# A change to a kernel

A Trainium2 kernel in raw Bass. Each change is traced through the code before it is run; then its result is given, and at the end why.

## The inputs

From the reference program:

~~~python
D_MODEL = 1024
BATCH = 1
SEQ = 256
DEPTH = 2
N_HEADS = 16
HEAD_DIM = D_MODEL // N_HEADS
MOBA_BLOCK = 256
MOBA_TOPK = 3
Q_CHUNK = 32
ROPE_THETA = 10000.0
RWKV_HEAD = 64
RWKV_HEADS = D_MODEL // RWKV_HEAD
DECAY_LORA = 64
AAA_LORA = 64
GATE_LORA = 128
LNX_EPS = 64e-5
D_FF = ((8 * D_MODEL // 3 + 127) // 128) * 128
CONV_WIDTH = 3
N_MIXERS = 2
N_ATTN_LAYERS = (DEPTH + N_MIXERS - 1) // N_MIXERS
N_RWKV_LAYERS = DEPTH // N_MIXERS
RMS_EPS = 1e-6
_first_inputs = first_inputs
_narrow_inputs = first_inputs
CHUNK = 64
Q_BLOCK = 128
D_MIX = D_MODEL
LRU_WIDTH = D_MIX // 2
LRU_BLOCKS = 8
LRU_BLOCK_W = LRU_WIDTH // LRU_BLOCKS
CONV_W = 4
RG_C = 8.0
ATTN_WIDTH = D_MIX - LRU_WIDTH
DIFF_HEADS = 4
DIFF_VDIM = ATTN_WIDTH // DIFF_HEADS
DIFF_DH = DIFF_VDIM // 2
D_IN = 2 * LRU_WIDTH + 3 * ATTN_WIDTH
D_FF_2 = 3 * D_MODEL
N_EXPERTS = 8
TOP_K = 2
N_DENSE = (DEPTH + 1) // 2
N_MOE = DEPTH // 2
EPS = 1e-6
MAX_OFFSET_CHUNKS = 64
_drawn_inputs = setup_inputs
def setup_inputs(seed=0):
    out = dict(first_inputs(seed))
    for name, value in second_inputs(seed + 1).items():
        if name != "x":
            out[name + "_2"] = value
    return out
def setup_inputs(seed=0):
    import zlib
    import numpy as np
    out = dict(_drawn_inputs(seed))
    spreads = {}
    factors = {'ada_b_2': 8.0,
     'ln1_g_2': 8.0,
     'ln2_g_2': 8.0,
     'conv_b_2': 64.0,
     'gate_a_w_2': 64.0,
     'gate_a_b_2': 64.0,
     'gate_x_w_2': 48.984,
     'gate_x_b_2': 64.0,
     'lru_lambda_2': 63.072,
     'lam_q1_2': 8.0,
     'lam_k1_2': 8.0,
     'lam_q2_2': 8.0,
     'lam_k2_2': 8.0,
     'subln_g_2': 8.0,
     'moe_router_2': 3.509,
     'moe_w_gate_2': 3.381,
     'moe_w_up_2': 3.159,
     'moe_w_down_2': 3.151,
     'final_g_2': 8.39,
     'conv_w_2': 8.0}
    for name, (base, spread) in spreads.items():
        noise = np.random.default_rng([zlib.crc32(name.encode()), seed]).standard_normal(out[name].shape)
        drawn = base * np.exp(spread * noise) if base else spread * noise
        out[name] = __import__('jax').numpy.asarray(drawn.astype(out[name].dtype))
    for name, factor in factors.items():
        out[name] = (out[name] * factor).astype(out[name].dtype)
    return out
~~~

## The kernel

This version passes the check below. Parts that the changes do not touch are left out, as marked.

~~~python
from contextlib import ExitStack, contextmanager
import math
import numpy as np
import concourse.bass as bass
from concourse import mybir
# ... lines 6 to 11 stand in the diff
P = 128
T = 256
TT = T // P
D = 1024
KT = D // P
# ... lines 17 to 26 left out
DH = 64
CHUNKS = F2 // 512
EXPERT_BLOCKS = 6 * CHUNKS
CONST = {}
def const_table():
    cols, at = [], 0
    def add(name, a):
        nonlocal at
        CONST[name] = (at, a.shape[1])
        cols.append(a.astype(np.float32))
        at += a.shape[1]
    i = np.arange(P)
    row, col = i[:, None], i[None, :]
    add("ident", np.eye(P))
    add("rms_eps", np.full((P, 1), RMS_EPS))
    inv2 = np.float32(10000.0) ** (-np.arange(0, DH, 2, dtype=np.float32) / np.float32(DH))
    add("inv", np.tile(inv2.astype(np.float32)[:, None], (4, 1)))
    add("ones", np.ones((P, P)))
    rot = np.zeros((P, P))
# ... lines 46 to 49 left out
    inv = (1.0 / (np.float32(10000.0) ** (np.arange(0, DH, 2, dtype=np.float32) / np.float32(DH)))).astype(np.float32)
    ang = (np.arange(T, dtype=np.float32)[:, None] * inv[None, :]).astype(np.float32)
    ang = np.tile(ang.T, (4, 1))
    add("cos", np.cos(ang))
    add("sin", np.sin(ang))
    tri = np.where(col <= row, 0.0, -BIG)
    add("causal", np.concatenate([tri, np.zeros((P, P)), tri], 1))
    add("before", (row < col) * 1.0)
    add("iota", np.tile(col, (P, 1)))
    strict, incl = (row < col) * 1.0, (row <= col) * 1.0
    add("pairmask", np.concatenate([strict, incl, strict, incl], 1))
# ... lines 61 to 66 stand in the diff
def head_table():
    i = np.arange(P)
    pick = np.zeros((P, KT, HEADS))
# ... lines 70 to 72 left out
    spread = np.zeros((P, KT, P))
    spread[:HEADS] = pick.transpose(2, 1, 0)
    return np.ascontiguousarray(np.concatenate([pick.reshape(P, -1), spread.reshape(P, -1)], 1).astype(np.float32))
# ... lines 76 to 78 left out
VECTORS = [
# ... lines 80 to 125 left out
    for n, (name, at, rows, c) in enumerate(order):
# ... lines 127 to 133 left out
    for j, (kind, c, half) in enumerate(order):
# ... lines 135 to 146 left out
def vector_layout(inputs):
    rows = np.concatenate([np.asarray(inputs[name]).reshape(-1, P) for name, n in VECTORS])
# ... lines 149 to 151 left out
        self.sem, self.n = sem, 0
# ... lines 153 to 160 left out
def build(nc, a, out):
    with ExitStack() as ctx:
# ... lines 163 to 171 left out
        def open_joint():
            stack = ExitStack()
# ... lines 174 to 178 left out
        def sb(name, shape, dt=F32, stage=ctx):
            names[name] = names.get(name, 0) + 1
            if names[name] > 1:
                name = f"{name}_{names[name]}"
            return stage.enter_context(nc.sbuf_tensor(name, shape, dt))
        def sem(name):
            return ctx.enter_context(nc.semaphore(name))
        pb = [ctx.enter_context(nc.psum_tensor(f"bank{i}", [P, 512], F32)) for i in range(8)]
# ... lines 187 to 192 left out
        resid = sb("resid", [P, TT, D])
        xn = sb("xn", [P, TT, D])
        AT = sb("AT", [P, KT, T])
        stat = sb("stat", [P, 64])
        def const(name, lo=0, n=None):
            at, width = CONST[name]
            return cst[:, at + lo:at + lo + (width if n is None else n)]
# ... lines 200 to 214 left out
        normed = sem("normed")
# ... lines 216 to 220 left out
        ident = const("ident")
        first, ffn_plan = {}, {}
        moe_first = 0
        for (name, at, rows, c) in dense_order():
# ... lines 225 to 262 left out
        def feed(sp, upto=None):
# ... lines 264 to 304 left out
        class Norm:
# ... lines 306 to 330 left out
            def act_rows(self, act):
# ... lines 332 to 334 left out
                for t in range(TT):
                    bias = const("rms_eps")
                    for h, w in enumerate(self.halves[t]):
# ... lines 338 to 344 left out
                        if two and h == 0:
                            bias = stat[:, 4 + t:5 + t]
                            nc.scalar.activation(bias, stat[:, 2 * t:2 * t + 1], ACT.Identity, scale=1.0 / D,
                                                 bias=const("rms_eps")).then_inc(squares, 1)
# ... lines 349 to 374 left out
            def dve_rows(self, dve):
                for t in range(TT):
# ... lines 377 to 379 left out
                    for w in self.halves[t]:
                        nc.vector.tensor_scalar(xn[:, t, w], resid[:, t, w], root, None, ALU.mult).then_inc(normed, 1)
# ... lines 382 to 405 left out
            def pe(self, pe):
                done = self.normed
                for t in range(TT):
                    for w in self.halves[t]:
                        done += 1
                        pe.wait_ge(normed, done)
# ... lines 412 to 417 left out
        class TwoNorms(Norm):
# ... lines 419 to 428 left out
            def load(self, sp):
                sp.dma_start(self.final[:], a["norm_final"].rearrange("(a d) -> a d", a=1).broadcast_to([P, D])).then_inc(gain_in, 16)
            def added(self, dve, t, h):
# ... lines 432 to 435 left out
                nc.vector.tensor_tensor(xn[:, t, w], resid[:, t, w], self.final[:, w], ALU.mult).then_inc(normed, 1)
            def act_rows(self, act):
# ... lines 438 to 446 left out
                for t in range(TT):
                    for h in range(2):
# ... lines 449 to 457 left out
                        act.wait_ge(normed, self.weighed + 2 * t + h + 1)
                        square(t, h, xn, 10 + 2 * t + h)
                    act.wait_ge(normed, self.weighed + 2 * TT + t + 1)
# ... lines 461 to 467 left out
            def dve_rows(self, dve):
                col = lambda i, t: stat[:, i + t:i + t + 1]
                def first_root(t):
                    dve.wait_ge(rooted, self.rooted + 2 * t + 1)
                    dve_step.link(dve, nc.vector.reciprocal(col(6, t), col(6, t)))
                    nc.vector.scalar_tensor_tensor(col(16, t), col(6, t), 1.0 / D, col(6, t), ALU.mult, ALU.mult).then_inc(normed, 1)
                def second_root(t):
# ... lines 475 to 477 left out
                    for w in self.halves[t]:
                        nc.vector.tensor_scalar(xn[:, t, w], xn[:, t, w], col(18, t), None, ALU.mult).then_inc(normed, 1)
# ... lines 480 to 488 left out
        squares_made, roots_made, normed_made = [0], [0], [0]
# ... lines 490 to 581 left out
        C2 = float(np.round((TWO_PI - C1) * 2 ** 21) / 2 ** 21)
# ... lines 583 to 586 left out
        V = sb("Vr", [P, TT, D], stage=rwkv)
# ... lines 588 to 594 left out
        posb = sb("posb", [P, T], I32, stage=heads_stage)
        posq = sb("posq", [P, TT], I32, stage=heads_stage)
        fl = sb("fl", [P, 4, T], stage=heads_stage)
        cq = sb("cq", [P, TT], stage=heads_stage)
        lams = sb("lams", [P, 4, 2, DH], stage=heads_stage)
        dots = sb("dots", [P, 2, 2], stage=heads_stage)
        sp8 = sb("sp8", [P, 6, 8], stage=heads_stage)
        stages = open_joint()
        with ExitStack() as stage:
            x_in = sem("x_in")
            early_in = sem("early_in")
            norm = Norm(lambda f: v("norm_mix", f), turns=0, then=0, look=1, joined=False)
            no = norm.no
            ahead(SPLITS)
            with engine_programs() as block:
                @block.sync
                def _(sp):
                    sp.dma_start(cst[:, 0:EARLY], a["consts"][:, 0:EARLY]).then_inc(early_in, 16)
                    sp.dma_start(resid[:], a["x"][0].rearrange("(t p) d -> p t d", p=P)).then_inc(x_in, 16)
                    feed(sp, 3)
                    sp.dma_start(cst[:, EARLY:ROPE], a["consts"][:, EARLY:ROPE]).then_inc(cst_in, 16)
                    feed(sp, 5)
                    sp.dma_start(cst[:, ROPE:], a["consts"][:, ROPE:]).then_inc(cst_rest, 16)
                    feed(sp)
# ... lines 619 to 625 left out
                @block.scalar
                def _(act):
                    act.dma_start(vec[:], a["vectors"]).then_inc(setup_in, 16)
                    act.wait_ge(early_in, 16)
                    nc.scalar.activation(stat[:, 8:9], const("rms_eps"), ACT.Sqrt)
                    act.wait_ge(x_in, 16)
                    norm.act_rows(act)
                    act.wait_ge(setup_in, 16)
                    norm.act_columns(act)
                @block.tensor
                def _(pe):
# ... lines 637 to 645 left out
        Va = sb("V", [P, TT, D], stage=heads_stage)
# ... lines 647 to 658 left out
        with ExitStack() as stage:
# ... lines 660 to 666 left out
            st = sb("st", [P, 8, 2, 6], stage=stage)
# ... lines 668 to 678 left out
            with engine_programs() as block:
# ... lines 680 to 683 left out
                def _(pe):
                    def score(p):
# ... lines 686 to 688 left out
                        for lo, hi, keys in ((0, P, P), (P, 384, T)):
                            for i in range(2):
                                rows = slice(DH * i, DH * i + DH)
# ... lines 692 to 746 left out
                def _(act):
                    def exps(p):
                        act.wait_ge(maxed, p + 1)
                        for i in range(2):
                            for t, (lo, hi) in enumerate(spans):
                                nc.scalar.activation(S[:, p % 2, i, lo:hi], S[:, p % 2, i, lo:hi], ACT.Exp, scale=sc,
                                                     bias=st[:, p, i, t:t + 1], accum_out=st[:, p, i, 2 + t:3 + t]).then_inc(exped, 1)
# ... lines 754 to 798 left out
                def _(dve):
# ... lines 800 to 863 left out
                    def first_half(p):
# ... lines 865 to 877 left out
                        ts(st[:, p, :, 0:2], st[:, p, :, 0:2], -sc, None, ALU.mult).then_inc(maxed, 1)
# ... lines 879 to 947 left out
        def ffn(name, no, then, norm, conv=None, scale=None, finished=None):
# ... lines 949 to 960 left out
            with ExitStack() as stage:
# ... lines 962 to 971 left out
                with engine_programs() as block:
                    @block.sync
                    def _(sp):
# ... lines 975 to 977 left out
                        sp.dma_start(silu_c[:], a["c_2"].broadcast_to([P, D])).then_inc(c_in, 16)
# ... lines 979 to 1233 left out
        with ExitStack() as stage:
# ... lines 1235 to 1249 left out
            with engine_programs() as block:
# ... lines 1251 to 1368 left out
                def _(act):
                    for c in range(4):
                        at_round(act, numbers[0], c, mix[:, 0])
                    for q in range(12):
# ... lines 1373 to 1394 left out
                        if q == 7:
# ... lines 1396 to 1399 left out
                            nc.scalar.activation(fac[:], fac[:], ACT.Exp, scale=CD).then_inc(exps, 1)
                            act.wait_ge(exps, 1)
# ... lines 1402 to 1408 stand in the diff
        q_done, q_copied, off_done, off_copied = (sem(n) for n in ("q_done", "q_copied", "off_done", "off_copied"))
        solved, handed, o_done, o_read = ([sem(f"{n}{i}") for i in range(2)] for n in ("solved", "handed", "o_done", "o_read"))
        W_TOP, U_TOP, W_LOW, U_LOW = 1, 2, 3, 4
        tok_done, tok_copied, s_done, s_copied = (sem(n) for n in ("tok_done", "tok_copied", "s_done", "s_copied"))
        late_in = sem("late_in")
# ... lines 1414 to 1419 left out
        Y = xn
        with ExitStack() as stage:
            Q32 = 32
            AD = sb("AD", [P, 32, 256], stage=stage)
            XT = sb("XT", [P, 32, DH], stage=stage)
            BE = ring[:].rearrange("p r n -> p (r n)").rearrange("p (h n) -> p h n", h=32)
            cells = lambda z, at: z[:].rearrange("p a b -> p (a b)")[:, 1024 * at:1024 * at + 1024].rearrange("p (a b) -> p a b", b=Q32)
            N, Z, X, Q = cells(AT, 0), cells(AT, 1), cells(xn, 0), cells(xn, 1)
            W, U = (AT[:, 4 * i:4 * i + 4, :].rearrange("p k t -> p (k t)").rearrange("p (a f n) -> p a f n", a=2, f=8) for i in range(2))
# ... lines 1429 to 1449 left out
            def root_of(act, c):
                act.wait_ge(y_var, c + 1)
                nc.scalar.activation(per_head(1, c), per_head(1, c), ACT.Sqrt, scale=1.0 / DH, bias=const("lnx_eps")).then_inc(y_root, 1)
            def bonus_term(dve, c):
                dve.wait_ge(late_in, 32)
# ... lines 1455 to 1473 left out
            with engine_programs() as block:
                @block.sync
                def _(sp):
                    sp.wait_ge(be_done, 8)
                    sp.dma_start(lw, a["rwkv_lnx_w"][0:1, :].broadcast_to([P, D])).then_inc(late_in, 16)
                    sp.dma_start(lb, a["rwkv_lnx_b"][0:1, :].broadcast_to([P, D])).then_inc(late_in, 16)
                    for par in range(2):
                        sp.wait_ge(o_done[par], 1)
                    feed(sp, n0 + 2)
# ... lines 1483 to 1492 stand in the diff
                        for f in range(4 * g, 4 * g + 4):
# ... lines 1494 to 1593 left out
                    for c in range(2):
                        for j in range(16):
                            for p in range(2):
                                rows, below = slice(DH * p, DH * p + 32), slice(DH * p + 32, DH * p + 64)
# ... lines 1598 to 1601 left out
                    for c in range(2):
                        pe.wait_ge(q_copied, c + 1)
                        for j in range(16):
                            for p in range(2):
                                rows, below = slice(DH * p, DH * p + 32), slice(DH * p + 32, DH * p + 64)
# ... lines 1607 to 1661 left out
                def _(act):
# ... lines 1663 to 1698 left out
                    for c in range(2):
                        act.wait_ge(off_done, c + 1)
                        for p in range(2):
                            rows = slice(DH * p, DH * p + 32)
# ... lines 1703 to 1718 left out
                def _(dve):
# ... lines 1720 to 1722 left out
                    for j, i in enumerate(FIRST_BE):
                        dve.wait_ge(be_done, j + 1)
                        for par in range(2):
                            ins = tt(BE[:, be(0, par, 2 * i):be(0, par, 2 * i) + 2, :].rearrange("p h n -> p (h n)"),
                                     pb[2 * i + par][:], const("pairmask"), ALU.mult)
                        ins.then_inc(be_masked, 1)
                    dve.wait_ge(ad_read, 4)
                    dve.wait_ge(bonus_done, 1)
                    for b in range(4):
# ... lines 1732 to 1738 stand in the diff
                        L(tt(o, N[:, w:, j:w].broadcast_to([P, n, w]), Z[:, j:w, 0:w].broadcast_to([P, n, w]), ALU.mult))
                        L(tt(Z[:, w:, 0:w], Z[:, w:, 0:w], o, ALU.subtract))
                    dve.wait_ge(bonus_done, 2)
                    for b in (0, 2):
                        rows = slice(32 * b, 32 * b + 32)
                        ins = nc.vector.transpose(X[rows, :, :].rearrange("p h c -> p c h"), Z[rows, :, :].rearrange("p r c -> p c r"))
# ... lines 1745 to 1748 left out
                    for b in (1, 3, 0, 2):
                        rows, cols = slice(32 * b, 32 * b + 32), slice(32 * (b % 2), 32 * (b % 2) + 32)
                        ins = nc.vector.transpose(XT[rows, :, cols].rearrange("p h r -> p r h"), Z[rows, :, :])
# ... lines 1752 to 1755 left out
                    mask = const("pairmask", 0, 256).rearrange("p (a n) -> p a n", a=1).broadcast_to([P, 4, 256])
                    incl = const("pairmask", C, C).rearrange("p (a n) -> p a n", a=1).broadcast_to([P, 16, C])
# ... lines 1758 to 1797 left out
        with ExitStack() as stage:
# ... lines 1799 to 1802 left out
            with engine_programs() as block:
# ... lines 1804 to 1833 left out
                def _(pe):
                    for par in range(2):
                        pe.wait_ge(o_read[par], 2)
                    for t in range(TT):
                        pe.wait_ge(y_ready, t + 1)
                        for b in range(4):
                            for i in range(2):
                                f = 2 * b + i
                                ins = nc.tensor.transpose(pb[b][:, i * T + t * P:i * T + (t + 1) * P],
                                                          Y[:, t, f * P:(f + 1) * P], ident)
# ... lines 1844 to 1857 left out
        final_gain = sb("norm_final", [P, D], stage=final_stage)
        norm = TwoNorms(final_gain, gain_of(0, 0), shift(0, 0), turns=4, then=first["win0"], look=2)
# ... lines 1860 to 1866 stand in the diff
        lru_conv = sem("lru_conv")
        lru_gate = sem("lru_gate")
# ... lines 1869 to 1877 left out
        def mixer(l, no, then, norm):
# ... lines 1879 to 1882 left out
            with ExitStack() as stage:
                QK = sb(f"QK{l}", [P, 8, T], stage=stage)
                V = sb(f"V{l}", [P, TT, 512], stage=stage)
                xp = sb(f"xp{l}", [P, 4, T + 3], stage=stage)
# ... lines 1887 to 1890 left out
                e2, th = (xn[:, i, :].rearrange("p (f t) -> p f t", f=4) for i in range(2))
# ... lines 1892 to 1895 left out
                S = AT[:].rearrange("p k t -> p (k t)").rearrange("p (h c n) -> p h c n", h=2, c=2)
                st = sb(f"st{l}", [P, 4, 2, 3, TT], stage=stage)
# ... lines 1898 to 1905 left out
                with engine_programs() as block:
# ... lines 1907 to 1909 left out
                    @block.gpsimd
                    def _(pool):
# ... lines 1912 to 1920 stand in the diff
                                               a[name][l, par::2].rearrange("n h k -> h n k")).then_inc(lru_in, 16)
                    @block.tensor
                    def _(pe):
# ... lines 1924 to 1930 left out
                        def rotation(b):
# ... lines 1932 to 1934 left out
                            nc.tensor.matmul(pb[2][:], const("rot"), raw[:, b % 2, :], start=True, stop=True).then_inc(rot2, 1)
# ... lines 1936 to 1948 left out
                        def score(h):
# ... lines 1950 to 1952 left out
                            for t in range(TT):
                                for c in range(2):
                                    rows = slice(DH * c, DH * c + DH)
# ... lines 1956 to 2024 left out
                    def _(act):
# ... lines 2026 to 2041 left out
                        def exps(h):
                            act.wait_ge(d_maxed, 4 * l + h + 1)
                            for c in range(2):
                                for t in range(TT):
                                    w = slice(t * T, (t + 1) * T)
                                    nc.scalar.activation(S[:, h % 2, c, w], S[:, h % 2, c, w], ACT.Exp, scale=sc,
                                                         bias=st[:, h, c, 0, t:t + 1],
                                                         accum_out=st[:, h, c, 1, t:t + 1]).then_inc(d_exped, 1)
# ... lines 2050 to 2099 left out
                        nc.scalar.activation(ov[:], ov[:], ACT.Sqrt, scale=1.0 / P, bias=const("rms_eps")).then_inc(o_root, 1)
# ... lines 2101 to 2105 left out
                    def _(dve):
# ... lines 2107 to 2113 left out
                        def with_sin(b):
                            dve.wait_ge(rot2, 4 * l + b + 1)
                            L(nc.vector.tensor_tensor(three(rs[:, b % 2, :]), three(pb[2][:]), sin, ALU.mult))
                            to = (0, 4, 2, 6)[b]
                            nc.vector.tensor_tensor(QK[:, to:to + 2, :].rearrange("p f t -> p (f t)"), rc[:, b % 2, :],
# ... lines 2119 to 2125 stand in the diff
                            for ft in range(4):
                                w = v("conv_w_2", (l * 4 + 3 - i) * 4 + ft)
                                src, dst = xp[:, ft, 3 - i:3 - i + T], xc[:, ft, :]
# ... lines 2129 to 2136 left out
                        def first_half(h):
# ... lines 2138 to 2151 left out
                            nc.vector.tensor_scalar(st[:, h, :, 0, :], st[:, h, :, 0, :], -sc, None, ALU.mult).then_inc(d_maxed, 1)
# ... lines 2153 to 2213 left out
                        for c in range(2):
                            w = slice(2 * c, 2 * c + 2)
                            nc.vector.tensor_tensor(AT[:, w, :], xc[:, w, :], yr[:, w, :], ALU.mult).then_inc(at_ready[c], 1)
# ... lines 2217 to 2226 left out
                        for b in range(2):
                            nc.vector.tensor_scalar(AT[:, 4 + 2 * b:6 + 2 * b, :].rearrange("p f t -> p (f t)"), pb[b][:],
# ... lines 2229 to 2238 left out
        norm = Norm(gain_of(1, 0), shift(1, 0), turns=6, then=first["win1"], look=2)
        ffn(2, no, first["win1"], norm, scale=gates[0][:, 1, :], finished=1)
# ... lines 2241 to 2247 stand in the diff
        slot_no = sb("slot_no", [P, 2, TT, EXPERTS])
# ... lines 2249 to 2254 stand in the diff
            lg = sb("lg", [P, TT, E], stage=stage)
            w3 = [sb(f"w3_{i}", [P, TT, E], stage=stage) for i in range(6)]
            m = sb("m", [P, 8, TT], stage=stage)
            cn = sb("cn", [P, 4, E], stage=stage)
# ... lines 2259 to 2268 left out
            with engine_programs() as block:
                @block.sync
# ... lines 2271 to 2276 stand in the diff
                    pool.memset(yacc[:], 0.0).then_inc(m_y, 4)
                @block.tensor
                def _(pe):
                    pe.wait_ge(columns, 8)
                    pe.wait_ge(late_in, 48)
                    for t in range(TT):
                        for k in range(KT):
                            ins = nc.tensor.matmul(pb[0][:, t * E:(t + 1) * E], AT[:, k, t * P:(t + 1) * P], router[:, k, :],
# ... lines 2285 to 2288 left out
                    nc.tensor.matmul(pb[1][:, 0:E], const("before"), sel[:, 0, :], start=True, stop=True)
                    nc.tensor.matmul(pb[1][:, E:2 * E], const("before"), sel[:, 1, :], start=True, stop=False)
                    nc.tensor.matmul(pb[1][:, E:2 * E], const("ones"), sel[:, 0, :], start=False, stop=True)
                    nc.tensor.matmul(pb[1][:, 2 * E:3 * E], const("ones"), sel[:, 0, :], start=True, stop=False)
                    nc.tensor.matmul(pb[1][:, 2 * E:3 * E], const("ones"), sel[:, 1, :], start=False, stop=True).then_inc(routed, 1)
# ... lines 2294 to 2300 left out
                def _(dve):
# ... lines 2302 to 2327 left out
                    L(ts(w3[4][:].rearrange("p t e -> p (t e)"), pb[1][:, 0:TT * E], 1.0, None, ALU.add))
# ... lines 2329 to 2331 left out
                    L(ts(cn[:, 0, :], pb[1][:, 2 * E:3 * E], float(P), None, ALU.is_gt))
                    L(nc.vector.tensor_tensor_scan(cn[:, 1, :], const("ones", 0, E), cn[:, 0, :], 0.0, ALU.mult, ALU.add))
                    L(tt(cn[:, 2, :], cn[:, 1, :], cn[:, 0, :], ALU.subtract))
                    dve_step.mark(nc.vector.tensor_copy(info[0:1, 0:E], cn[0:1, 0, :]))
                    dve_step.mark(nc.vector.tensor_copy(info[0:1, E:2 * E], cn[0:1, 2, :]))
                    dve_step.mark(nc.vector.tensor_copy(info[0:1, 2 * E:3 * E], cn[0:1, 1, :]))
# ... lines 2338 to 2343 stand in the diff
            sg = sb("msg", [P, 2, 512], stage=stage)
            hh = sb("mhh", [P, 2, 512], stage=stage)
            xp = [sb(z, [P, KT, P], F32R, stage) for z in ("xg_hi", "xg_lo")]
            hT = [sb(z, [P, 2, 512], F32R, stage) for z in ("hT_hi", "hT_lo")]
            oe = [sb(z, [P, D], F32R, stage) for z in ("moe_hi", "moe_lo")]
            first_use = {key: j for j, key in enumerate(order)}
            CH = CHUNKS
# ... lines 2351 to 2359 left out
            def gather(pe, n):
                pe.wait_ge(m_sel, n + 1)
                for b in range(2):
                    for k in range(4):
                        f = 4 * b + k
# ... lines 2365 to 2370 stand in the diff
                    pe.wait_ge(m_oe, s * 2 + 2)
                for b in range(2):
                    if t:
                        pe.wait_ge(m_y, s * 4 + (5 + b))
                    nc.tensor.matmul(pb[6 + b][:], ST[:, t * P:(t + 1) * P], oe[0][:, b * 512:(b + 1) * 512],
                                     start=True, stop=False)
                    nc.tensor.matmul(pb[6 + b][:], ST[:, t * P:(t + 1) * P], oe[1][:, b * 512:(b + 1) * 512],
                                     start=False, stop=True).then_inc(m_sc, 1)
            def pe_pass(pe, e, n, second, span, kind):
                if kind == "extra":
                    gather(pe, n)
                pe.wait_ge(m_xlo, n + 1)
                def up(name, c, bank):
                    for half in range(2):
                        arrival(pe, n, (name, c, half))
                        slot = slot_of[name, c, half]
                        for k in range(4):
                            for x, w in PARTS:
                                ins = nc.tensor.matmul(bank[:], xp[x][:, 4 * half + k, :], split[w][:, slot, k * 512:(k + 1) * 512],
                                                       start=(half == 0 and k == 0 and w + x == 0),
                                                       stop=(half == 1 and k == 3 and x == 1))
                        ins.then_inc(used, 1)
                for i in range(CH + 1):
# ... lines 2394 to 2399 stand in the diff
                    if i:
                        c = i - 1
                        pe.wait_ge(m_h, n * CH + i)
                        if c == 1:
                            pe.wait_ge(m_gtc, n + 1)
                        for q in range(4):
                            ins = nc.tensor.transpose(pb[4 + c % 2][:, q * P:(q + 1) * P], hh[:, c % 2, q * P:(q + 1) * P], ident)
                        ins.then_inc(m_t, 1)
                    if i < CH:
                        if i >= 2:
                            pe.wait_ge(m_h, n * CH + (i - 1))
                        up("up", i, pb[2 + i % 2])
                    if i == 0:
                        if kind != "extra":
                            scatter(pe, n, 1)
# ... lines 2415 to 2422 stand in the diff
                        pe.wait_ge(m_hlo, n * CH + i)
                        for half in range(2):
                            arrival(pe, n, ("down", c, half))
                            slot = slot_of["down", c, half]
                            for f in range(2):
                                q = 2 * half + f
                                for x, w in PARTS:
                                    for b in range(2):
                                        ins = nc.tensor.matmul(pb[6 + b][:], hT[x][:, c % 2, q * P:(q + 1) * P],
                                                               split[w][:, slot, f * D + b * 512:f * D + (b + 1) * 512],
                                                               start=(c == 0 and q == 0 and w + x == 0),
                                                               stop=(c == CH - 1 and q == 3 and x == 1))
                            ins.then_inc(used, 1)
                if kind != "main":
# ... lines 2437 to 2444 left out
            def act_gathered(act, n):
                act.wait_ge(m_gath, n * 2 + 1)
# ... lines 2447 to 2451 left out
                nc.scalar.copy(xp[0][:], xg[:]).then_inc(m_xhi, 1)
            def act_pass(act, e, n, second, span, kind):
# ... lines 2454 to 2457 left out
                for i in range(CH + 1):
                    if i < CH:
                        hi_to(first_use["gate", i, 1] + 3)
                        act.wait_ge(used, after(n, ("gate", i, 1)))
                        if i >= 2:
                            act.wait_ge(m_h, n * CH + (i - 1))
                        nc.scalar.activation(sg[:, i % 2, :], pb[i % 2][:], ACT.Silu).then_inc(m_sg, 1)
                    if i:
                        c = i - 1
                        act.wait_ge(m_t, n * CH + i)
# ... lines 2468 to 2472 left out
                    if i == 0:
                        act.wait_ge(m_gt, n + 1)
                        nc.scalar.copy(ST[:], pb[5][:, 0:T]).then_inc(m_gtc, 1)
# ... lines 2476 to 2481 left out
                act.wait_ge(used, after(n, ("down", CH - 1, 1)))
                act.wait_ge(m_sc, n * 4 + 4)
                for b in range(2):
                    nc.scalar.copy(oe[0][:, b * 512:(b + 1) * 512], pb[6 + b][:]).then_inc(m_oh, 1)
                hi_to(span[1])
            def select(dve, e, n, second):
# ... lines 2488 to 2490 left out
                ins.then_inc(m_sel, 1)
            def dve_gathered(dve, n):
                dve.wait_ge(m_gath, n * 2 + 2)
# ... lines 2494 to 2497 left out
                dve.wait_ge(m_xhi, n + 1)
                nc.vector.tensor_tensor(xp[1][:], xg[:], xp[0][:].bitcast(F32), ALU.subtract).then_inc(m_xlo, 1)
# ... lines 2500 to 2506 left out
            def keep_gate(dve, e, s):
                if s is not None:
                    dve.wait_ge(m_y, s * 4 + 8)
                nc.vector.tensor_copy(gcol[:], gate_w[:, :, bass.ds(e, 1)]).then_inc(m_gc, 1)
            def dve_pass(dve, e, n, second, span, kind):
                lo_to = up_to(moe_lo, dve, n, span)
                if kind == "extra":
# ... lines 2514 to 2516 left out
                for i in range(CH + 1):
                    if i < CH:
                        lo_to(first_use["gate", i, 1] + 3)
                    if i == 0 and kind != "extra":
                        dve.wait_ge(m_gc, n + 1)
                        add_results(dve, n, 0)
                    if i:
                        c = i - 1
                        dve.wait_ge(m_ht, n * CH + i)
                        nc.vector.tensor_tensor(hT[1][:, c % 2, :], pb[4 + c % 2][:], hT[0][:, c % 2, :].bitcast(F32),
                                                ALU.subtract).then_inc(m_hlo, 1)
                    if i < CH:
                        lo_to(first_use["up", i, 1] + 3)
                        dve.wait_ge(m_sg, n * CH + (i + 1))
                        dve.wait_ge(used, after(n, ("up", i, 1)))
# ... lines 2532 to 2537 stand in the diff
                        keep_gate(dve, e, n)
                    if i == 2 and kind == "main":
                        dve.wait_ge(m_gt, n + 1)
                        select(dve, e + 1, n + 1, False)
                    if 0 < i < CH:
                        lo_to(first_use["down", i - 1, 1] + 3)
                lo_to(first_use["down", CH - 1, 1] + 2)
                if kind == "main":
                    dve_gathered(dve, n + 1)
                lo_to(first_use["down", CH - 1, 1] + 3)
                dve.wait_ge(used, after(n, ("down", CH - 1, 1)))
                for b in range(2):
                    w = slice(b * 512, (b + 1) * 512)
                    dve.wait_ge(m_oh, n * 2 + (b + 1))
                    nc.vector.tensor_tensor(oe[1][:, w], pb[6 + b][:], oe[0][:, w].bitcast(F32), ALU.subtract).then_inc(m_oe, 1)
                lo_to(span[1])
                if kind != "main":
                    dve.wait_ge(m_gc, n + 2)
                    add_results(dve, n + 1, 0)
                    add_results(dve, n + 1, 1)
            def second_passes(eng, one_pass):
                total = eng.value_load(info[0:1, 3 * E - 1:3 * E], min_val=0, max_val=E)
                with eng.If(total > 0):
                    with eng.Fori(0, E) as e:
                        over = eng.value_load(info[0:1, bass.ds(e, 1)], min_val=0, max_val=1)
                        with eng.If(over > 0):
                            rank = eng.value_load(info[0:1, bass.ds(e + E, 1)], min_val=0, max_val=E - 1)
                            one_pass(eng, e, rank + E, True, (0, EXPERT_BLOCKS), "extra")
            def sp_second(sp, e, n, second, span, kind):
                for j in range(EXPERT_BLOCKS):
                    load(sp, e, n, j)
            with engine_programs() as block:
                @block.sync
                def _(sp):
                    with sp.Fori(0, E - 1) as e:
# ... lines 2573 to 2579 left out
                    for j in range(RING, EXPERT_BLOCKS):
                        load(sp, E - 1, E - 1, j)
                    second_passes(sp, sp_second)
                @block.gpsimd
# ... lines 2584 to 2590 stand in the diff
                    one_pass(eng, E - 1, E - 1, False, (SPLITS, EXPERT_BLOCKS), "last")
                    second_passes(eng, one_pass)
# ... lines 2593 to 2599 stand in the diff
                    act_gathered(act, 0)
                    all_passes(act, act_pass)
# ... lines 2602 to 2609 left out
            gain = sb("final_gain", [P, D], stage=stage)
            with engine_programs() as block:
                @block.sync
                def _(sp):
                    sp.dma_start(gain[:], a["final_g_2"].rearrange("(a d) -> a d", a=1).broadcast_to([P, D])).then_inc(gain_in, 16)
# ... lines 2615 to 2621 stand in the diff
                    for t in range(TT):
                        act.wait_ge(summed, sums[0] + t + 1)
                        nc.scalar.activation(xn[:, t, :], resid[:, t, :], ACT.Square, accum_out=stat[:, t:t + 1]).then_inc(squares, 1)
                        act.wait_ge(squares, squares_made[0] + t + 1)
                        nc.scalar.activation(stat[:, t:t + 1], stat[:, t:t + 1], ACT.Sqrt, scale=1.0 / D,
                                             bias=const("rms_eps")).then_inc(rooted, 1)
                @block.vector
                def _(dve):
                    for t in range(TT):
                        dve_step.link(dve, nc.vector.tensor_tensor(yacc[:, t, :], yacc[:, t, :], gates[1][:, 1, :], ALU.mult))
                        nc.vector.tensor_tensor(resid[:, t, :], resid[:, t, :], yacc[:, t, :], ALU.add).then_inc(summed, 1)
                    dve.wait_ge(gain_in, 32)
                    for t in range(TT):
                        dve.wait_ge(rooted, roots_made[0] + t + 1)
                        dve_step.link(dve, nc.vector.reciprocal(stat[:, t:t + 1], stat[:, t:t + 1]))
                        nc.vector.scalar_tensor_tensor(resid[:, t, :], resid[:, t, :], stat[:, t:t + 1], gain[:],
                                                       ALU.mult, ALU.mult).then_inc(normed, 1)
_OUT = (1, T, D)
# ... lines 2640 to 2655 left out
~~~

## The check

Each version is built for the chip and then run in the instruction-level simulator with its race detector on. The run must end, and the outputs must be finite and agree with the reference within bounds. A version can fail by a data race, a semaphore race, a deadlock, NaN or inf, wrong values, a read of memory that it has not written, or a refusal by the build. The simulator fills memory that was never written with NaN and refuses most reads of bytes that still belong to an earlier tile.

## Change 1, to the kernel above

~~~diff
--- before.py
+++ after.py
@@ -6,6 +6,7 @@
 F32 = mybir.dt.float32
 F32R = mybir.dt.float32r
 I32 = mybir.dt.int32
+U32 = mybir.dt.uint32
 ALU = mybir.AluOpType
 ACT = mybir.ActivationFunctionType
 AX = mybir.AxisListType.X
@@ -61,6 +62,7 @@
     add("headones", (row // DH == col // DH) * 1.0)
     add("headsel", np.stack([i < DH, i >= DH], 1) * 1.0)
     add("lnx_eps", np.full((P, 1), LNX_EPS))
+    add("token", np.stack([i, i + P], 1))
     add("iota8", np.tile(np.arange(8)[None], (P, 2)))
     return np.ascontiguousarray(np.concatenate(cols, 1))
 CONSTS = const_table()
@@ -1402,7 +1404,7 @@
                             nc.scalar.activation(Ls, Ls, ACT.Exp, scale=-CD).then_inc(exps, 1)
                     round_to(act, n0)
         ad_done, ad_read, be_done, be_read, be_masked = (sem(n) for n in ("ad_done", "ad_read", "be_done", "be_read", "be_masked"))
-        inv_clear = sem("inv_clear")
+        cleared = sem("cleared")
         bonus_out = sem("bonus_out")
         x_ready = sem("x_ready")
         xt_ready = sem("xt_ready")
@@ -1483,10 +1485,10 @@
                 @block.gpsimd
                 def _(pool):
                     pool.wait_ge(bonus_done, 1)
-                    pool.memset(Z.rearrange("p a b -> p (a b)"), 0.0).then_inc(inv_clear, 1)
-                    pool.wait_ge(inv_clear, 1)
-                    pool.memset(AT[:].rearrange("p a b -> p (a b)")[:, 1024:2048:33], 1.0).then_inc(inv_clear, 1)
-                    pool.memset(XT[:], 0.0).then_inc(inv_clear, 1)
+                    pool.memset(Z.rearrange("p a b -> p (a b)"), 0.0).then_inc(cleared, 1)
+                    pool.wait_ge(cleared, 1)
+                    pool.memset(AT[:].rearrange("p a b -> p (a b)")[:, 1024:2048:33], 1.0).then_inc(cleared, 1)
+                    pool.memset(XT[:], 0.0).then_inc(cleared, 1)
                 @block.tensor
                 def _(pe):
                     def four_products(c, g, part, base):
@@ -1732,7 +1734,7 @@
                         rows = slice(32 * b, 32 * b + 32)
                         dve_step.mark(nc.vector.transpose(N[rows, :, :], AD[rows, :, 32 * b:32 * b + 32].rearrange("p h j -> p j h")))
                     dve_step.wait(dve)
-                    dve.wait_ge(inv_clear, 3)
+                    dve.wait_ge(cleared, 3)
                     for j in range(31):
                         n, w = 31 - j, j + 1
                         o = outer[:, 0:n * w].rearrange("p (a b) -> p a b", a=n)
@@ -1860,7 +1862,6 @@
         ffn(1, no, first["win0"], norm, conv=1, finished=0)
         final_stage.close()
         lru_in = sem("lru_in")
-        pads_clear = sem("pads_clear")
         win_read = sem("win_read")
         rot2 = sem("rot2")
         rotated2 = sem("rotated2")
@@ -1912,9 +1913,9 @@
                         pool.wait_ge(summed, begun)
                         for b in bd:
                             ins = pool.memset(b[:], 0.0)
-                            ins.then_inc(pads_clear, 1)
-                        pool.memset(xp[:, :, 0:3], 0.0).then_inc(pads_clear, 1)
-                        pool.wait_ge(pads_clear, 3 * l + 3)
+                            ins.then_inc(cleared, 1)
+                        pool.memset(xp[:, :, 0:3], 0.0).then_inc(cleared, 1)
+                        pool.wait_ge(cleared, 3 * l + 6)
                         for b, name in zip(bd, ("gate_a_w_2", "gate_x_w_2")):
                             for par in range(2):
                                 pool.dma_start(b[DH * par:DH * par + DH, :, DH * par:DH * par + DH],
@@ -2119,7 +2120,7 @@
                                                     rs[:, b % 2, :], ALU.add).then_inc(rotated2, 1)
                         def conv(i):
                             if i == 0:
-                                dve.wait_ge(pads_clear, 3 * l + 3)
+                                dve.wait_ge(cleared, 3 * l + 6)
                                 dve.wait_ge(win_read, 10 * l + X1 + 1)
                             else:
                                 dve_step.wait(dve)
@@ -2241,7 +2242,7 @@
         mixer(1, norm.no, moe_first - 2, lambda: Norm(gain_of(1, 1), shift(1, 1), turns=7, parts=False))
         m_sel, m_gath, m_xg, m_gt, m_gtc, m_sg, m_h = (sem("m_" + n) for n in ("sel", "gath", "xg", "gt", "gtc", "sg", "h"))
         m_t, m_ht, m_oe, m_sc, m_y = (sem("m_" + n) for n in ("t", "ht", "oe", "sc", "y"))
-        m_xhi, m_xlo, m_hlo, m_oh, m_gc, m_st = (sem("m_" + n) for n in ("xhi", "xlo", "hlo", "oh", "gc", "st"))
+        m_xhi, m_xlo, m_hlo, m_oh, m_gc = (sem("m_" + n) for n in ("xhi", "xlo", "hlo", "oh", "gc"))
         routed = sem("routed")
         r_exp = sem("r_exp")
         r_top = sem("r_top")
@@ -2249,6 +2250,10 @@
         gate_w = sb("gate_w", [P, TT, EXPERTS])
         info = sb("info", [1, 3 * EXPERTS], I32)
         yacc = sb("yacc", [P, TT, D])
+        rows_at = sb("rows_at", [P, 1], I32)
+        kept_rows = nc.dram_tensor("kept_rows", (T, D), F32).ap()
+        row_found, rows_in = sem("row_found"), sem("rows_in")
+        row_read = sem("row_read")
         E = EXPERTS
         with ExitStack() as stage:
             router = sb("router", [P, KT, E], stage=stage)
@@ -2271,6 +2276,9 @@
                 def _(sp):
                     sp.wait_ge(summed, sums[0])
                     sp.dma_start(router[:], a["moe_router_2"][0].rearrange("(k p) n -> p k n", p=P)).then_inc(late_in, 16)
+                    sp.wait_ge(normed, normed_made[0])
+                    for t in range(TT):
+                        sp.dma_start(kept_rows[t * P:(t + 1) * P, :], xn[:, t, :]).then_inc(late_in, 16)
                 @block.gpsimd
                 def _(pool):
                     pool.wait_ge(summed, sums[0])
@@ -2338,6 +2346,7 @@
         close_joint(stages)
         with ExitStack() as stage:
             xg = sb("xg", [P, KT, P], stage=stage)
+            rows = sb("rows", [P, D], stage=stage)
             Sel = sb("Sel", [P, TT, P], stage=stage)
             ST = sb("ST", [P, T], F32R, stage)
             gcol = sb("gcol", [P, TT, 1], stage=stage)
@@ -2365,6 +2374,19 @@
                         for t in range(TT):
                             ins = nc.tensor.matmul(pb[2 * b][:, k * P:(k + 1) * P], xn[:, t, f * P:(f + 1) * P], Sel[:, t, :],
                                                    start=(t == 0), stop=(t == 1))
+                    ins.then_inc(m_gath, 1)
+            def find_rows(pe, n):
+                pe.wait_ge(m_sel, n + 1)
+                pe.wait_ge(m_sg, n * CH - (CH - 3))
+                for t in range(TT):
+                    ins = nc.tensor.matmul(pb[0][:, 0:1], Sel[:, t, :], const("token", t, 1), start=(t == 0), stop=(t == 1))
+                ins.then_inc(row_found, 1)
+            def turn_rows(pe, n):
+                pe.wait_ge(rows_in, n * 16)
+                for b in range(2):
+                    for k in range(4):
+                        f = 4 * b + k
+                        ins = nc.tensor.transpose(pb[2 * b][:, k * P:(k + 1) * P], rows[:, f * P:(f + 1) * P], ident)
                     ins.then_inc(m_gath, 1)
             def scatter(pe, s, t):
                 if t == 0:
@@ -2394,6 +2416,8 @@
                     if i < CH:
                         if i >= 2:
                             pe.wait_ge(m_sg, n * CH + (i - 1))
+                        if i == 4 and kind == "main":
+                            pe.wait_ge(row_read, n + 1)
                         up("gate", i, pb[i % 2])
                     if i == 0 and kind != "extra":
                         scatter(pe, n, 0)
@@ -2415,8 +2439,10 @@
                         for t in range(TT):
                             ins = nc.tensor.transpose(pb[5][:, t * P:(t + 1) * P], Sel[:, t, :], ident)
                         ins.then_inc(m_gt, 1)
+                    if i == 3 and kind == "main":
+                        find_rows(pe, n + 1)
                     if i == CH and kind == "main":
-                        gather(pe, n + 1)
+                        turn_rows(pe, n + 1)
                     if i:
                         if c == 0:
                             pe.wait_ge(m_y, n * 4 + 8)
@@ -2532,6 +2558,9 @@
                         if i >= 2:
                             dve.wait_ge(m_t, n * CH + (i - 1))
                         nc.vector.tensor_tensor(hh[:, i % 2, :], sg[:, i % 2, :], pb[2 + i % 2][:], ALU.mult).then_inc(m_h, 1)
+                    if i == 3 and kind == "main":
+                        dve.wait_ge(row_found, n + 1)
+                        nc.vector.tensor_copy(rows_at[:], pb[0][:, 0:1]).then_inc(row_read, 1)
                     if i == 0 and kind != "extra":
                         add_results(dve, n, 1)
                     if i == 0:
@@ -2584,7 +2613,11 @@
                 def _(pool):
                     for z in oe:
                         pool.memset(z[:].bitcast(F32), 0.0).then_inc(m_oe, 1)
-                    pool.memset(ST[:].bitcast(F32), 0.0).then_inc(m_st, 1)
+                    pool.memset(ST[:].bitcast(F32), 0.0).then_inc(cleared, 1)
+                    pool.wait_ge(late_in, 80)
+                    for e in range(E - 1):
+                        pool.wait_ge(row_read, e + 1)
+                        pool.indirect_dma_start(rows[:], None, kept_rows, bass.IndirectOffsetOnAxis(ap=rows_at[:].bitcast(U32), axis=0)).then_inc(rows_in, 16)
                 def all_passes(eng, one_pass):
                     with eng.Fori(0, E - 1) as e:
                         one_pass(eng, e, e, False, (SPLITS, EXPERT_BLOCKS + SPLITS), "main")
@@ -2593,7 +2626,7 @@
                 @block.tensor
                 def _(pe):
                     gather(pe, 0)
-                    pe.wait_ge(m_st, 1)
+                    pe.wait_ge(cleared, 10)
                     all_passes(pe, pe_pass)
                 @block.scalar
                 def _(act):
@@ -2615,7 +2648,7 @@
                     for t in range(TT):
                         sp.wait_ge(normed, normed_made[0] + t + 1)
                         sp.dma_start(out[0, t * P:(t + 1) * P, :], resid[:, t, :]).then_inc(late_in, 16)
-                    sp.wait_ge(late_in, 80)
+                    sp.wait_ge(late_in, 112)
                 @block.scalar
                 def _(act):
                     nc.scalar.activation(stat[:, 8:9], const("rms_eps"), ACT.Sqrt)
~~~

### Trace

1. Hunks in order.
- `U32` is added.
- Const "token", [128, 2], holding i and i+128, goes in before "iota8".
- `inv_clear`, `pads_clear` and `m_st` become one semaphore, `cleared`, with thresholds 1, 3, `3 * l + 6` and 10.
- New storage: `rows_at` [128,1] I32, DRAM `kept_rows` (256, 1024), `rows` [128,1024] F32. New semaphores: `row_found`, `rows_in`, `row_read`.
- The router block's sync program gains two stores of `xn` to `kept_rows`, both incrementing `late_in`.
- PE gains `find_rows` (bank pb[0], column 0) and `turn_rows` (pb[0], pb[2]). A wait on `row_read` precedes gate chunk 4. `turn_rows` replaces `gather(pe, n + 1)`.
- DVE copies pb[0] column 0 into `rows_at` at i == 3.
- Pool issues seven indirect DMAs.
- The last `late_in` wait goes from 80 to 112.

2. Does `cleared` count right? The inverse stage gives Z 1, AT diagonal 2, XT 3, and DVE waits for 3. Mixer 0 adds two `bd` memsets and one `xp` memset, reaching 6 = 3*0+6. Mixer 1 reaches 9 = 3*1+6. The ST memset makes 10, and PE waits for 10. All increments come from Pool, and every threshold equals the full total at its place, so no later clear can stand in for an earlier one.

3. Is the token operand sound? `Sel[:, t, :]` is [128 tokens, 128 slots] and `const("token", t, 1)` is [128,1], so the output is [128,1] in pb[0]. A filled slot gets its index, 0 to 255. An empty slot gets 0 and fetches row 0, which is in bounds. Its ST row is zero, so finite data there adds zero in `scatter`. The table was loaded long before through `cst[:, ROPE:]` or an earlier slice. The slice limits are left out, but all three loads belong to the first block.

4. Does `find_rows` overwrite a live pb[0]? CH = 3072/512 = 6. In pass n it is called with n+1, so the wait is (n+1)*6 - 3 = 6n+3. Gates 0, 2 and 4 use pb[0]; 6n+3 means the Silu of chunk 2 has finished reading. For n=0 that is 3, for n=3 it is 21, for n=6 it is 39. Gate 4 then waits `row_read >= n + 1`, so DVE has finished its copy before PE writes that bank again. The bank is guarded on both sides.

5. Can PE and DVE block each other there? `find_rows` needs `m_sel >= n + 2`, from DVE's `select(dve, e + 1, n + 1, False)` at i == 2. That waits `m_gt >= n + 1`, from PE's Sel transposes, which come earlier in PE's order. At i == 3 DVE does `hT[1]` for chunk 2 and `hh` for chunk 3, then waits `row_found`. PE reaches `find_rows` after up 3 and before gate 4, so the gate 4 weights that DVE prepares later are not needed first. Gate 4 on PE comes after down 2, and `row_read` needs only work already passed. No cycle appears.

6. Is `rows` reused safely? For e=0 Pool waits `row_read >= 1`, issues the DMA, and PE waits `rows_in >= 16`. For e=1 `row_read` 2 follows `row_found` 2, whose matmul is behind the transposes of `rows` from pass 0 on PE; the tensor page keeps matmuls in program order. `rows_at` is rewritten only after that same chain, so DMA 0 has landed. At e=6, `rows_in` is 112 = 7*16. Only one gather is in flight per threshold, and the last pass needs none. In `turn_rows`, pb[0] and pb[2] are free: the chunk 5 transposes already waited `m_h` at 6n+6. `m_gath` still gets two increments.

7. Are the rows in DRAM the same ones? `gather` multiplied `xn[:, t, ...]` by Sel. The stores take `xn` after `normed_made[0]` increments, and Pool waits `late_in >= 80` before reading. Earlier increments are 32 (lnx), 16 (router) and 32 (stores), totalling 80. That wait demands everything.

8. Another reader of `late_in` needs the same count. PE in the router block still has `pe.wait_ge(late_in, 48)` before reading `router`. Before the change, 32 + 16 = 48 was the whole total, so 48 proved that the router had landed. Now sync issues the router load (+16), then `sp.wait_ge(normed, normed_made[0])`, then two stores (+16 each) on the same semaphore. Does anything make the router load finish before a store is issued? `normed` comes from the norm's arithmetic on `resid`, which never reads `router`. PE's other wait, `columns >= 8`, also comes from the norm. The sync program has no wait on `late_in` between them.

9. Could the queue itself order them? The Trainium skill's DMA page says that completion is not FIFO per issuing engine, and that when two DMAs in flight share a semaphore, one's early increments can fill the other's count. Its HWDGE section adds that the sequencer posts 16-k at once for narrow transfers. Starting at 32, nine increments from the router load and seven from the first store give 48 with router bytes missing. The first block's loads on this same queue use `early_in`, `x_in`, `cst_in` and `cst_rest` separately, so the kernel does not otherwise lean on such an order. The PE wait can be met by different increments.

10. Correction of scale for step 9: the router load is issued at `summed >= sums[0]` and the stores only after the norm, so in time the load may well be finished first. The values would then be right, but time is not an ordering edge.

11. The remaining places. The final total is 80 + 32 = 112, which matches. Semaphores grow by one net and `rows` adds 4 KiB per partition; neither total can be formed from the printed lines. `indirect_dma_start` on gpsimd with a DRAM source and SBUF indices is a legal kind, and source and destination are both F32, so nothing is cast. The final stage's writes to `xn` come after the stores through Pool, `rows_in`, PE and DVE.

12. Weighing: the row gather, bank and loop counts close. The one open fault is `pe.wait_ge(late_in, 48)` with two unordered stores on the same semaphore. It is met in the router block, ahead of every new MoE access. A semaphore race is the expected report; a pass would need the checker to treat the sync queue as completing in order.

Verdict before the run: it fails with a semaphore race (chance of passing: 27 in 100).

### Result

The version failed with a semaphore race.

~~~text
SemaphoreRace: PE (I-12727) waits for semaphore $202 late_in >= 48, which can be met by SP (I-12715) (incremented it to 48) and also by SP (I-12718) (incremented it to 80): on hardware the wait may pass after either.
~~~

## Trying a fix

Steps 8 and 9 found it: PE's `pe.wait_ge(late_in, 48)` is I-12727, and likely the router load is I-12715 and the second store I-12718, at 80. The stores must follow the counted increments; an SP wait supplies that without another semaphore.

~~~diff
--- before.py
+++ after.py
@@ -2277,4 +2277,5 @@
                     sp.wait_ge(summed, sums[0])
                     sp.dma_start(router[:], a["moe_router_2"][0].rearrange("(k p) n -> p k n", p=P)).then_inc(late_in, 16)
+                    sp.wait_ge(late_in, 48)
                     sp.wait_ge(normed, normed_made[0])
                     for t in range(TT):
~~~

Only 32 + 16 can reach 48 before a store is issued, so both stores' increments come after those that PE counts. SP cannot block, since the router load precedes its wait. The totals 80 and 112 stay, and no semaphore or space is added. The out stores follow Pool's wait through `rows_in`, PE and DVE. The remaining risk is a hidden fault in the row gather, whose counts closed in steps 4 to 6. Chance of passing: 84 in 100.

The patched version passed the check.

The pass confirms that the wait on 48 was the fault, and shows no second fault behind it in the simulator; the patched version was not run on a chip. The patch cures the race: SP issues neither store until the router load has landed. It gives up the overlap of that load with the stores and keeps the whole row gather. Putting the stores on an earlier semaphore that nothing else still uses, with Pool's wait moved to it and the last wait on `late_in` back at 80, would be another cure.

## Why change 1 failed

The deciding rule is on the Trainium skill's DMA page: a wait below the full total of the DMAs in flight on one semaphore can pass before the earlier one has landed. Before the change the two lnx loads and the router load were the whole total, which protected the read of `router`. A chip is exposed too: the page reports stale reads from such sharing. How often it would strike here was not run.

The trace in hindsight. The verdict before the run was right, and by the real cause. Step 8 decided it by asking what the surviving wait still proved; step 9 supplied the DMA rule, and its split of 9 + 7 = 16 on top of 32 recounts correctly. Step 3 left the slice limits open and step 11 the space and semaphore totals, because those lines are left out. The patched version keeps `find_rows`, `turn_rows`, the `cleared` counts, the indirect gather and the waits for 80 and 112 unchanged, so its pass supports steps 2 to 7 and 11 in the simulator. It also answers the doubts about space and legality as far as the build goes. Step 10's remark that the load may well land first was not tested.

To carry over. When a change adds DMA increments to an existing semaphore, recheck every older wait on it: a threshold that was the full total becomes a partial one unless the new DMAs are issued only after that total is reached, or are ordered after the wait itself.
